# A change to a kernel

A Trainium2 kernel in raw Bass. Each change is traced through the code before it is run; then its result is given, and at the end why.

## The inputs

From the reference program:

~~~python
D_MODEL = 1024
BATCH = 1
SEQ = 256
DEPTH = 2
GRID_W = 64
CTX_LEN = 256
HEAD_DIM = 64
BRANCH_WIDTH = D_MODEL // 2
N_BRANCH = 4
DIFF_HEADS = BRANCH_WIDTH // (2 * HEAD_DIM)
NA_HEADS = BRANCH_WIDTH // HEAD_DIM
NA_KH = 8
NA_KW = 16
GQA_Q_HEADS = BRANCH_WIDTH // HEAD_DIM
GQA_KV_HEADS = 2
SWA_Q_HEADS = BRANCH_WIDTH // HEAD_DIM
SWA_KV_HEADS = 2
SWA_WINDOW = 128
Q_BLOCK = 128
D_FF = ((8 * D_MODEL // 3 + 255) // 256) * 256
FFN_RES_WEIGHT = 0.5
ROPE_THETA = 10000.0
NORM_EPS = 1e-6
N_MOD = 9
kernel_name = "hybrid_gated_branch_dit_block"
_drawn_inputs = setup_inputs
def setup_inputs(seed: int = 0) -> dict:
    key = jax.random.key(seed)
    ks = jax.random.split(key, 20)
    _, in_width = _segments()
    f32 = jnp.float32
    def w(k, shape, fan_in, mult=1.0):
        return jax.random.normal(k, shape, f32) * (mult * fan_in ** -0.5)
    def gain(k, shape):
        return 1.0 + 0.05 * jax.random.normal(k, shape, f32)
    return {
        "x": jax.random.normal(ks[0], (BATCH, SEQ, D_MODEL), f32),
        "c": jax.random.normal(ks[1], (BATCH, D_MODEL), f32),
        "ctx": jax.random.normal(ks[2], (BATCH, CTX_LEN, D_MODEL), f32),
        "c_ctx": jax.random.normal(ks[3], (D_MODEL,), f32),
        "w_mod": w(ks[4], (DEPTH, D_MODEL, N_MOD * D_MODEL), D_MODEL, 0.5),
        "b_mod": 0.02 * jax.random.normal(ks[5], (DEPTH, N_MOD * D_MODEL), f32),
        "norm_gain": gain(ks[6], (DEPTH, 6, D_MODEL)),
        "ffn_w_gate": w(ks[7], (DEPTH, 2, D_MODEL, D_FF), D_MODEL),
        "ffn_w_up": w(ks[8], (DEPTH, 2, D_MODEL, D_FF), D_MODEL),
        "ffn_w_down": w(ks[9], (DEPTH, 2, D_FF, D_MODEL), D_FF),
        "w_in": w(ks[10], (DEPTH, D_MODEL, in_width), D_MODEL),
        "w_branch": w(ks[11], (DEPTH, N_BRANCH, BRANCH_WIDTH, D_MODEL), BRANCH_WIDTH),
        "w_out": w(ks[12], (DEPTH, D_MODEL, D_MODEL), D_MODEL),
        "diff_lambda": 0.1 * jax.random.normal(ks[13], (DEPTH, 4, HEAD_DIM), f32),
        "diff_subln": gain(ks[14], (DEPTH, 2 * HEAD_DIM)),
        "na_bias": 0.1 * jax.random.normal(ks[15], (DEPTH, NA_HEADS, 2 * NA_KH - 1, 2 * NA_KW - 1), f32),
        "qk_norm": gain(ks[16], (DEPTH, 2, HEAD_DIM)),
        "sink": 0.5 * jax.random.normal(ks[17], (DEPTH, SWA_Q_HEADS), f32),
    }
def setup_inputs(seed=0):
    import zlib
    import numpy as np
    out = dict(_drawn_inputs(seed))
    spreads = {}
    factors = {'diff_lambda': 4.549,
     'diff_subln': 2.866,
     'na_bias': 32.311,
     'qk_norm': 8.0,
     'sink': 63.607}
    for name, (base, spread) in spreads.items():
        noise = np.random.default_rng([zlib.crc32(name.encode()), seed]).standard_normal(out[name].shape)
        drawn = base * np.exp(spread * noise) if base else spread * noise
        out[name] = jnp.asarray(drawn.astype(out[name].dtype))
    for name, factor in factors.items():
        out[name] = (out[name] * factor).astype(out[name].dtype)
    return out
~~~

## The kernel

This version passes the check below. Parts that the changes do not touch are left out, as marked.

~~~python
import math
from contextlib import ExitStack
import numpy as np
import concourse.bass as bass
from concourse import mybir
F32 = mybir.dt.float32
F32R = mybir.dt.float32r
ALU = mybir.AluOpType
ACT = mybir.ActivationFunctionType
AX = mybir.AxisListType
P = 128
D = 1024
DEPTH = 2
S_X = 256
S_C = 256
S_ALL = S_X + S_C
GRID_W = 64
HD = 64
KT = D // P
BW = D // 2
BT = BW // P
FF = ((8 * D // 3 + 255) // 256) * 256
FT = FF // P
N_MOD = 9
MODT = N_MOD * KT
# ... lines 26 to 30 left out
UNIT = 8 * P
SLOTS = 4
AHEAD = 2
DOWN_K = (6, 5, 6, 5)
DOWN_WIDTH = max(DOWN_K) * P
MOD_FIRST = 2 * KT
BRANCHES = "ABCD"
N_K = {"A": BT, "B": BT, "C": 1, "D": 1}
SMALL = {}
_at = 0
for _name, _w in (("c", KT * 2), ("b_mod", DEPTH * MODT * 2), ("gain", DEPTH * 6 * KT), ("lam", DEPTH * 4 * HD),
                  ("subln", DEPTH), ("qk_gain", DEPTH * 2), ("sink", DEPTH * 8), ("cos", S_X), ("sin", S_X),
                  ("ident", P), ("pairs", P), ("mask", 2 * 2 * P)):
# ... lines 44 to 69 stand in the diff
    def at(self, k):
        return self.base + k
# ... lines 72 to 74 left out
    def new(self, name, total):
        if name not in self.sems:
            self.sems[name] = self.ctx.enter_context(self.nc.semaphore(name))
            self.counts[name] = 0
        s = Signal(self.sems[name], self.counts[name])
        self.counts[name] += total
        return s
def past(k):
    return not isinstance(k, int) or k > 0
def repeat(eng, count, body):
    body(0)
    if count == 2:
        body(1)
# ... lines 88 to 95 stand in the diff
        del slab
        def place(name, shape, dt, at):
            return nc.alloc_sbuf_tensor_at(name, [P] + shape, dt, offset=start + at)
        KB = 1024
        at = 0
        raw = [place(f"raw{i}", [8, P], F32, at + 4 * KB * i) for i in range(SLOTS)]
        w_low = [place(f"w_low{i}", [8, P], F32R, at + 4 * KB * i) for i in range(SLOTS)]
        at += 16 * KB
        w_high = place("w_high", [SLOTS, 8, P], F32R, at); at += 16 * KB
# ... lines 105 to 107 left out
        h = place("h", [KT, S_ALL], F32, at); at += 16 * KB
        big = at; at += 88 * KB
        acc_at = at; at += 16 * KB
        smalls = place("smalls", [SMALL_W], F32, at); at += (SMALL_W * 4 + 31) // 32 * 32
# ... lines 112 to 120 stand in the diff
        stat = place("stat", [2, 6, 2], F32, at); at += 96
        lam = place("lam", [DEPTH, 8], F32, at); at += DEPTH * 32
        eps = place("eps", [2], F32, at); at += 32
        assert start + at <= nc.sbuf_usable_end, (start + at, nc.sbuf_usable_end)
# ... lines 125 to 136 left out
        pt_high = place("pt_high", [2, 4 * P], F32R, at_mix + 48 * KB)
        pt_low = place("pt_low", [2, 4 * P], F32R, at_mix + 52 * KB)
        prob = place("prob", [2, 2, S_ALL], F32, at_mix + 56 * KB)
        gate = place("gate", [KT, S_ALL], F32, at_mix + 64 * KB)
# ... lines 141 to 148 stand in the diff
            w //= n
            return smalls[:, a + layer * w:a + (layer + 1) * w]
        def smv(name, layer=0, n=1, pattern=None, **k):
            v = sm(name, layer, n)
            return v.rearrange(pattern, **k) if pattern else v
# ... lines 154 to 156 left out
        b_mod = smv("b_mod", pattern="p (t s) -> p t s", s=2)
        signals = Signals(nc, ctx)
        loaded = signals.new("inputs_loaded", 32)
        landed = [signals.new(f"weights_landed{i}", 0) for i in range(SLOTS)]
        high_made = signals.new("weights_high_made", 0)
        low_made = signals.new("weights_low_made", 0)
        used = signals.new("weights_used", 0)
# ... lines 164 to 168 left out
        def fetch(sp, n, width, j):
            if not isinstance(n, int) or n >= SLOTS:
                sp.wait_ge(used.sem, n - SLOTS + 1)
            src = weights[n, :, 0:width] if isinstance(n, int) else weights[bass.ds(n, 1), :, 0:width].rearrange("a p w -> (a p) w")
            sp.dma_start(raw[j][:, 0:width // P].rearrange("p a b -> p (a b)"), src).then_inc(landed[j].sem, 16)
        def split_high(act, n, n0, width=8):
            s = n0 % SLOTS
            act.wait_ge(landed[s].sem, (n0 // SLOTS + 1) * 16 + (n - n0) * (16 // SLOTS))
            act.activation(w_high[:, s, 0:width], raw[s][:, 0:width], ACT.Copy).then_inc(high_made.sem, 1)
        def split_low(dve, n, n0, width=8):
            dve.wait_ge(high_made.sem, n + 1)
            s = n0 % SLOTS
            dve.tensor_tensor(w_low[s][:, 0:width], raw[s][:, 0:width],
                              w_high[:, s, 0:width], ALU.subtract).then_inc(low_made.sem, 1)
        def product(pe, n, n0, outs, x_high, x_low, first=True, last=True, before=None):
            s = n0 % SLOTS
            pe.wait_ge(high_made.sem, n + 1)
            for o, terms in outs:
                for a, (w, x) in enumerate(terms):
                    if before:
                        before(x)
                    pe.matmul(o, w_high[:, s, w], x_high(x), start=first and a == 0, stop=False)
                    pe.matmul(o, w_high[:, s, w], x_low(x), start=False, stop=False)
            pe.wait_ge(low_made.sem, n + 1)
            for o, terms in outs:
                for a, (w, x) in enumerate(terms):
                    done = pe.matmul(o, w_low[s][:, w], x_high(x), start=False, stop=last and a == len(terms) - 1)
            done.then_inc(used.sem, 1)
# ... lines 197 to 223 stand in the diff
            def scalar(self, act): pass
            def vector(self, dve): pass
# ... lines 226 to 261 stand in the diff
                    dl = smv("lam", l, DEPTH, "p (a b d) -> p a b d", a=2, b=2)
                    prod = tmp[:, l, 0:2 * HD].rearrange("p (a d) -> p a d", a=2)
                    dve.tensor_tensor(prod, dl[:, :, 0], dl[:, :, 1], ALU.mult).then_inc(st.sem, 1)
                    dve.wait_ge(st.sem, st.at(5 * l + 1))
                    dve.tensor_reduce(lam[:, l, 0:2], prod, AX.X, ALU.add).then_inc(st.sem, 1)
                    dve.tensor_scalar(lam[:, l, 6:7], smv("subln", l, DEPTH), 1.0 - lam_init, None, ALU.mult).then_inc(st.sem, 1)
                    dve.wait_ge(self.lam_exp.sem, self.lam_exp.at(l + 1))
# ... lines 269 to 274 stand in the diff
            def __init__(self, layer, j, T, h_ready):
                self.l, self.j, self.T, self.h_ready = layer, j, T, h_ready
                self.shift = layer * MODT + 3 * j * KT
# ... lines 278 to 299 left out
            def tensor(self, pe):
                for k in range(KT):
                    pe.wait_ge(self.squared.sem, self.squared.at(k + 1))
                    if self.l == 0 and self.j == 0 and k == 0:
                        pe.wait_ge(ones_set.sem, ones_set.at(1))
# ... lines 305 to 311 stand in the diff
                d.then_inc(self.derived.sem, 1)
                dve.wait_ge(self.derived.sem, self.derived.at(1))
                dve.wait_ge(self.rstd_steps.sem, self.rstd_steps.at(2))
                def scale(k):
                    if past(k - 1):
                        dve.wait_ge(self.ready.sem, self.ready.at(k - 1))
# ... lines 318 to 322 left out
                for k in range(KT):
# ... lines 324 to 330 left out
                    i.then_inc(self.ready.sem, 1)
        def make_rstd(act, source, count, steps, total, into, scale, step=0):
            act.wait_ge(source.sem, source.at(count))
            act.activation(into, total, ACT.Ln, scale=scale, bias=eps[:, 0:1]).then_inc(steps.sem, 1)
            act.wait_ge(steps.sem, steps.at(step + 1))
            act.activation(into, into, ACT.Exp, scale=-0.5).then_inc(steps.sem, 1)
# ... lines 337 to 345 stand in the diff
            def tensor(self, pe):
                def two_tiles(i):
                    for f in range(2):
# ... lines 349 to 373 stand in the diff
                T = self.T
                def two_tiles(i):
# ... lines 376 to 385 stand in the diff
                        dve.tensor_tensor(hid[:, f, 0:T], silu_g[:, f, 0:T], ps[:, 2 * f + 1, 0:T], ALU.mult).then_inc(self.steps.sem, 1)
                        dve.wait_ge(self.steps.sem, self.steps.at(2 * t + 1))
                        dst_h = hid_high[:, bass.ds(t, 1), 0:T].rearrange("p a t -> p (a t)")
                        dst_l = hid_low[:, bass.ds(t, 1), 0:T].rearrange("p a t -> p (a t)")
# ... lines 390 to 398 stand in the diff
                self.added = signals.new("square_added", KT)
            def take(self, act, m, b):
                T = self.T
                act.activation(y[:, bass.ds(m, 1), 0:T].rearrange("p a t -> p (a t)"), ps[:, b, 0:T], ACT.Copy)
                if past(m - 1):
                    act.wait_ge(self.added.sem, self.added.at(m - 1))
                act.activation(sq[:, b, 0:T], ps[:, b, 0:T], ACT.Square).then_inc(self.copied.sem, 1)
            def add(self, dve, m, b):
                T = self.T
                dve.wait_ge(self.copied.sem, self.copied.at(m + 1))
                if isinstance(m, int) and m == 0:
                    dve.tensor_copy(ssq[:, 0:T], sq[:, b, 0:T]).then_inc(self.added.sem, 1)
                else:
                    if past(m):
                        dve.wait_ge(self.added.sem, self.added.at(m))
                    dve.tensor_tensor(ssq[:, 0:T], ssq[:, 0:T], sq[:, b, 0:T], ALU.add).then_inc(self.added.sem, 1)
        class Down(Result):
# ... lines 416 to 429 stand in the diff
                    body(i, False)
                if self.last:
                    body(KT // 2 - 1, True)
            def tensor(self, pe):
                pe.wait_ge(self.hidden.ready.sem, self.hidden.ready.at(FT))
                def two_rows(i, last):
# ... lines 436 to 475 stand in the diff
                self.derived = signals.new("post_derived", 1)
# ... lines 477 to 480 left out
            def tensor(self, pe):
                pe.wait_ge(self.result.added.sem, self.result.added.at(KT))
                pe.matmul(ps[:, 7, 0:self.T], ones[:, :], ssq[:, 0:self.T], start=True, stop=True).then_inc(self.summed.sem, 1)
            def scalar(self, act):
# ... lines 485 to 491 stand in the diff
                                                 op0=ALU.mult, op1=ALU.mult)
# ... lines 493 to 505 left out
                for k in range(KT):
# ... lines 507 to 509 left out
                    dve.tensor_tensor(h[:, k, 0:self.T], h[:, k, 0:self.T], tmp[:, k % 2, 0:self.T], ALU.add).then_inc(self.h_ready.sem, 1)
        class Branch(Stage):
            def __init__(self, layer, index, T, norm, before):
# ... lines 513 to 524 left out
                follows = BRANCHES[index + 1] if index + 1 < len(BRANCHES) else None
# ... lines 526 to 592 left out
            def first_projections(self, pe):
                W = [self.T] * BT + [S_ALL] * 2 * self.nk
                n1 = STARTS[self.l, "Aproj"]
                def four(i, base):
                    for c in range(4):
                        n = n1 + base + c
                        if past(4 * i + base + c - 1):
                            pe.wait_ge(self.projected.sem, self.projected.at(4 * i + base + c - 1))
                        w = W[base + c]
                        product(pe, n + 4 * i, n, [(ps[:, 6 + c % 2, 0:w], [(k, k) for k in range(KT)])],
                                lambda k: u_high[:, k, 0:w], lambda k: u_low[:, k, 0:w],
                                before=(lambda k: pe.wait_ge(self.norm.ready.sem, self.norm.ready.at(k + 1))) if base + c == 0 else None)
                four(0, 0)
                repeat(pe, 2, lambda i: four(i, BT))
            def window_unit(self, pe, w):
                kind, t, W = self.window[w]
# ... lines 609 to 625 left out
            def tensor(self, pe):
# ... lines 627 to 636 left out
                for kind, c, _ in self.carriers():
# ... lines 638 to 641 left out
                    for i in self.head_items(c):
# ... lines 643 to 647 left out
                        W = self.prep[i][1]
# ... lines 649 to 672 left out
                def mix(j):
# ... lines 674 to 686 left out
                for j in range(J):
                    a, z = self.share[j]
                    half = (a + z + 1) // 2
# ... lines 690 to 705 left out
            def window_taken(self, act, w):
                kind, t, W = self.window[w]
# ... lines 708 to 715 left out
            def head_norm(self, act, i):
                W = self.prep[i][1]
# ... lines 718 to 720 left out
            def head_square(self, act, i):
                slot, W, _, _ = self.prep[i]
# ... lines 723 to 730 left out
            def scalar(self, act):
                b, T, J = self.b, self.T, self.J
                if not self.before:
                    n1 = STARTS[self.l, "Aproj"]
                    W = [T] * BT + [S_ALL] * 2 * self.nk
                    act.wait_ge(h_saved.sem, h_saved.at(16 * (self.l + 1)))
                    def four(i, base):
                        for c in range(4):
                            n = n1 + base + c
                            split_next(act, split_high, n + 4 * i, n)
                            act.wait_ge(used.sem, n + 4 * i + 1)
                            slot = 4 * i + base + c
                            w = W[base + c]
                            act.activation(proj[:, bass.ds(slot, 1), 0:w].rearrange("p a t -> p (a t)"), ps[:, 6 + c % 2, 0:w], ACT.Copy)\
                                .then_inc(self.projected.sem, 1)
# ... lines 746 to 797 left out
                for j in range(J):
                    a, z = self.share[j]
                    half = (a + z + 1) // 2
# ... lines 801 to 841 left out
            def head_scale(self, dve, i):
                slot, W, _, _ = self.prep[i]
# ... lines 844 to 863 left out
            def vector(self, dve):
                b, T, J = self.b, self.T, self.J
                if not self.before:
                    n1 = STARTS[self.l, "Aproj"]
                    def four(i):
                        for c in range(4):
                            split_next(dve, split_low, n1 + c + 4 * i, n1 + c)
# ... lines 871 to 894 left out
                def row_max(j):
                    t, q, key, nkeys = self.steps[j]
                    both = ps[:, 0:2]
# ... lines 898 to 922 left out
                def scale_probs(j):
                    nkeys = self.steps[j][3]
                    st = stat[:, j % 2]
                    total = st[:, 2]
                    dve.wait_ge(self.expd.sem, self.expd.at(j + 1))
                    if b == "D":
                        dve.tensor_tensor(st[:, 5], st[:, 2], st[:, 4], ALU.add).then_inc(self.sums.sem, 1)
                        dve.wait_ge(self.sums.sem, self.sums.at(3 * j + 2))
                        total = st[:, 5]
# ... lines 932 to 950 left out
                def low_of_out(j):
                    t, q, _, _ = self.steps[j]
# ... lines 953 to 966 left out
                for j in range(J):
                    a, z = self.share[j]
                    half = (a + z + 1) // 2
# ... lines 970 to 990 left out
            def pool(self, pool):
                if not self.before:
                    pool.wait_ge(self.norm.ready.sem, self.norm.ready.at(KT))
                    pool.dma_start(h_kept, h[:, :, :]).then_inc(h_saved.sem, 16)
                if self.roped:
                    for i, (slot, W, hi, lo) in enumerate(self.prep):
                        x = proj[:, slot, 0:S_X]
                        pool.wait_ge(self.shuffled.sem, self.shuffled.at(i + 1))
                        pool.tensor_tensor(x, x, sm("cos"), ALU.mult).then_inc(self.cosined.sem, 1)
                if self.b == "B":
                    pool.wait_ge(self.before.sub_low.sem, self.before.sub_low.at(BT))
                    for j in range(8):
                        if past(j - 1):
                            pool.wait_ge(self.masked.sem, self.masked.at(j - 1))
                        pool.dma_start(na_bias[:, j % 2], na_rows[self.l, j]).then_inc(bias_landed[j % 2].sem, 16)
                if self.index == 3:
                    pool.wait_ge(self.part_low.sem, self.part_low.at(len(self.prep)))
                    pool.wait_ge(self.v_turned.sem, self.v_turned.at(4))
                    pool.dma_start(h[:, :, :], h_kept).then_inc(h_back.sem, 16)
        class Merge(Stage):
# ... lines 1011 to 1027 left out
            def vector(self, dve):
                for c in range(BT):
# ... lines 1030 to 1032 left out
                    for m in (2 * c, 2 * c + 1):
                        dve.wait_ge(self.high.sem, self.high.at(m + 1))
                        dve.scalar_tensor_tensor(out=a_low[:, m, 0:self.T], in0=acc[:, m, 0:self.T], scalar=0.5, in1=a_high[:, m, 0:self.T],
                                                 op0=ALU.mult, op1=ALU.subtract).then_inc(self.low.sem, 1)
# ... lines 1037 to 1071 stand in the diff
            last = layer == DEPTH - 1
            for j in range(3):
                T = S_ALL if j < 2 or not last else S_X
                norm = Norm(layer, j, T, h_ready)
# ... lines 1076 to 1093 left out
        if stop:
            del stages[stop:]
# ... lines 1096 to 1117 stand in the diff
            sp.wait_ge(stored.sem, 16 * KT)
        @block.gpsimd
        def _(pool):
# ... lines 1121 to 1125 left out
        def _(act):
# ... lines 1127 to 1132 left out
        def _(dve):
            for n in range(AHEAD):
                split_low(dve, n, n)
            dve.wait_ge(loaded.sem, loaded.at(32))
# ... lines 1137 to 1139 left out
        def _(pe):
            pe.wait_ge(ones_set.sem, ones_set.at(2))
            pe.wait_ge(loaded.sem, loaded.at(32))
# ... lines 1143 to 1147 left out
    seg, at = {}, 0
# ... lines 1149 to 1153 left out
def k8(w):
    n = w.shape[1] // P
    return w.reshape(KT, P, n, P).transpose(2, 1, 0, 3).reshape(n, P, UNIT)
def lay_out(inp):
# ... lines 1158 to 1183 stand in the diff
                k0 = 0
# ... lines 1185 to 1191 stand in the diff
        for i, b in enumerate(BRANCHES.lower()):
            q, wb = w_in[:, seg[b + "_q"]], a["w_branch"][l, i]
# ... lines 1194 to 1198 left out
        put(projections[0])
        for i in range(4):
            put(gates[i])
# ... lines 1202 to 1208 stand in the diff
    s["c"] = np.stack([a["c"][0].reshape(KT, P), a["c_ctx"].reshape(KT, P)], -1).transpose(1, 0, 2)
    s["b_mod"] = np.broadcast_to(a["b_mod"].reshape(DEPTH * MODT, P).T[:, :, None], (P, DEPTH * MODT, 2))
    s["gain"] = a["norm_gain"].reshape(DEPTH, 6, KT, P).transpose(3, 0, 1, 2)
# ... lines 1212 to 1220 left out
    part, half, fr = row // 32, row % 32 // 16, row % 16
# ... lines 1222 to 1228 left out
    small = np.concatenate([np.asarray(s[name]).reshape(P, w).astype(f) for name, (_, w) in SMALL.items()], 1)
# ... lines 1230 to 1232 left out
    r0, c0 = np.clip(r - kh // 2, 0, rows - kh), np.clip(c - NA_KW // 2, 0, GRID_W - NA_KW)
    inside = ((r[None] >= r0[:, None]) & (r[None] < r0[:, None] + kh) & (c[None] >= c0[:, None]) & (c[None] < c0[:, None] + NA_KW))
    dr = np.where(inside, r[None] - r[:, None] + NA_KH - 1, 0)
# ... lines 1236 to 1242 stand in the diff
    nc = bacc.Bacc("TRN2", target_bir_lowering=False, num_devices=1)
    arrays, args = {}, []
# ... lines 1245 to 1248 left out
    args.append(nc.dram_tensor("h_kept", (P, KT, S_ALL), F32, kind="Internal").ap())
# ... lines 1250 to 1254 left out
~~~

## The check

Each version is built for the chip and then run in the instruction-level simulator with its race detector on. The run must end, and the outputs must be finite and agree with the reference within bounds. A version can fail by a data race, a semaphore race, a deadlock, NaN or inf, wrong values, a read of memory that it has not written, or a refusal by the build. The simulator fills memory that was never written with NaN and refuses most reads of bytes that still belong to an earlier tile.

## Change 1, to the kernel above

~~~diff
--- before.py
+++ after.py
@@ -44,26 +44,26 @@
     SMALL[_name] = (_at, _w)
     _at += _w
 SMALL_W = _at
-def layer_units(layer):
-    out = [("mod", 0, MOD_FIRST if layer == 0 else 0)]
-    out += [("up0", 2 * FT, 2 * FT if layer == 0 else 0), ("down0", 4 * KT, 2 * KT if layer == 0 else 0)]
-    out += [("Aproj", 3 * BT, 0)]
+def layer_units():
+    out = [("up0", 2 * FT), ("down0", 4 * KT), ("Aproj", 3 * BT)]
     for b, follows in zip(BRANCHES, BRANCHES[1:] + " "):
-        out += [(b + "window", KT + (BT + 2 * N_K[follows] if follows in BRANCHES else 0), 0), (b + "mix", BT, 0)]
-    out += [("out", KT, KT if layer == DEPTH - 1 else 0)]
-    out += [("up2", 2 * FT, 2 * FT if layer == 0 else 0), ("down2", 4 * KT, 2 * KT if layer == 0 else 0)]
-    return out
-STRETCHES = [("mod",), ("up0",), ("down0",), ("Aproj",) + tuple(b + kind for b in BRANCHES for kind in ("window", "mix")) + ("out",),
+        out += [(b + "window", KT + (BT + 2 * N_K[follows] if follows in BRANCHES else 0)), (b + "mix", BT)]
+    return out + [("out", KT), ("up2", 2 * FT), ("down2", 4 * KT)]
+def unit_starts():
+    at, starts = 0, {}
+    for layer in range(DEPTH):
+        for name, n in layer_units():
+            starts[layer, name] = at
+            at += n
+    return starts, at
+STRETCHES = [("up0",), ("down0",), ("Aproj",) + tuple(b + kind for b in BRANCHES for kind in ("window", "mix")) + ("out",),
              ("up2",), ("down2",)]
-def unit_starts():
-    at, tile, starts, tiles = 0, 0, {}, {}
-    for layer in range(DEPTH):
-        for name, n, n_mod in layer_units(layer):
-            starts[layer, name], tiles[layer, name] = at, (tile if n_mod else None)
-            at += n + n_mod
-            tile += n_mod
-    assert tile == DEPTH * MODT
-    return starts, tiles, at
+MOD_BESIDE = {"up0": 2, "down0": 2, "up2": 2, "down2": 3}
+MOD_START, _at = {}, MOD_FIRST
+for _name, _tiles in (("up0", FT), ("down0", KT), ("up2", FT), ("down2", KT)):
+    MOD_START[_name] = _at
+    _at += MOD_BESIDE[_name] * _tiles
+assert _at == DEPTH * MODT
 class Signal:
     def __init__(self, sem, base):
         self.sem, self.base = sem, base
@@ -88,8 +88,8 @@
     elif count > 2:
         with eng.Fori(1, count) as i:
             body(i)
-def build(nc, tokens, small, weights, na_rows, h_kept, out, stop=None):
-    STARTS, MOD_TILES, N_UNITS = unit_starts()
+def build(nc, tokens, small, weights, w_mod, na_rows, h_kept, out, stop=None):
+    STARTS, N_UNITS = unit_starts()
     with ExitStack() as ctx:
         start = (nc.sbuf_base + 31) // 32 * 32
         slab = ctx.enter_context(nc.sbuf_tensor("slab", [P, 207 * 256 - 40], F32))
@@ -112,9 +112,10 @@
         mod = place("mod", [DEPTH * MODT, 2], F32, at); at += DEPTH * MODT * 8
         pre = place("pre", [3 * DEPTH, KT, 2], F32, at); at += 3 * DEPTH * KT * 8
         post = place("post", [3 * DEPTH, KT, 2], F32, at); at += 3 * DEPTH * KT * 8
-        c_split = place("c_split", [KT, 4], F32R, at); at += KT * 16
+        silu_c = place("silu_c", [KT, 2], F32, at); at += KT * 8
         sq = place("sq", [2, S_ALL], F32, at); at += 4 * KB
         rstd = place("rstd", [2, S_ALL], F32, at)
+        ssq = place("ssq", [S_ALL], F32, at + 2 * KB)
         na_bias = place("na_bias", [2, 2, S_X], F32, at); at += 4 * KB
         tmp = place("tmp", [2, S_ALL], F32, at); at += 4 * KB
         ones = place("ones", [P], F32, at); at += 512
@@ -141,8 +142,8 @@
         acc = place("acc", [KT, S_ALL], F32, acc_at)
         silu_g = place("silu_g", [2, S_ALL], F32, acc_at)
         hid = place("hid", [2, S_ALL], F32, acc_at + 4 * KB)
-        ssq = place("ssq", [S_ALL], F32, acc_at + 8 * KB)
-        silu_c = place("silu_c", [KT, 2], F32, acc_at)
+        mod_first = place("mod_first", [MOD_FIRST, 8, P], F32, big)
+        mod_raw = [place(f"mod_raw{i}", [8, P], F32, acc_at + 8 * KB + i * 4 * KB) for i in range(2)]
         ps = ctx.enter_context(nc.psum_tensor("ps", [P, 8, 512], F32))
         def sm(name, layer=0, n=1):
             a, w = SMALL[name]
@@ -197,27 +198,31 @@
         def split_next(act_or_dve, f, n, n0, width=8):
             if n0 + AHEAD < N_UNITS:
                 f(act_or_dve, n + AHEAD, n0 + AHEAD, width)
-        mod_part = signals.new("mod_part_added", 0)
+        mod_landed = [signals.new(f"mod_landed{i}", 0) for i in range(2)]
+        mod_used = signals.new("mod_used", 0)
         mod_added = signals.new("mod_added", 0)
-        c_parts = signals.new("c_parts", 2)
-        def mod_unit(pe, n, n0, pair, c):
-            bank, r = 4 + c // 2, c % 2
-            s = n0 % SLOTS
-            if r == 0 and past(pair - 1):
-                pe.wait_ge(mod_added.sem, pair - 1)
-            for part, w in ((high_made, w_high[:, s]), (low_made, w_low[s])):
-                pe.wait_ge(part.sem, n + 1)
-                for k in range(KT):
-                    done = pe.matmul(ps[:, bank, 4 * r:4 * r + 4], w[:, k], c_split[:, k], start=part is high_made and k == 0,
-                                     stop=part is low_made and k == KT - 1)
-            done.then_inc(used.sem, 1)
-        def mod_take(dve, n, pair, half):
-            tiles = bass.ds(2 * pair, 2)
-            z = ps[:, 4 + half, 0:8].rearrange("p (r c) -> p r c", c=4)
-            dve.wait_ge(used.sem, n + 1)
-            dve.tensor_tensor(mod[:, tiles], z[:, :, 0:2], b_mod[:, tiles], ALU.add).then_inc(mod_part.sem, 1)
-            dve.wait_ge(mod_part.sem, pair + 1)
-            dve.tensor_tensor(mod[:, tiles], z[:, :, 2:4], mod[:, tiles], ALU.add).then_inc(mod_added.sem, 1)
+        c_silu = signals.new("c_silu", 1)
+        def mod_fetch(pool, q, q0):
+            if isinstance(q, int) and q < MOD_FIRST + 2:
+                pool.wait_ge(mod_used.sem, MOD_FIRST)
+            else:
+                pool.wait_ge(mod_used.sem, q - 1)
+            src = w_mod[q] if isinstance(q, int) else w_mod[bass.ds(q, 1)].rearrange("a p w -> (a p) w")
+            pool.dma_start(mod_raw[q0 % 2][:, :, :].rearrange("p a b -> p (a b)"), src).then_inc(mod_landed[q0 % 2].sem, 16)
+        def mod_unit(pe, q, q0, w, c, half, behind):
+            if c == 0 and (not isinstance(q, int) or q >= 2 * behind):
+                pe.wait_ge(mod_added.sem, q - behind)
+            for k in range(KT):
+                done = pe.matmul(ps[:, 4 + half, 2 * c:2 * c + 2], w[:, k], silu_c[:, k], start=k == 0, stop=k == KT - 1)
+            done.then_inc(mod_used.sem, 1)
+        def mod_beside(pe, q, q0, c, half):
+            pe.wait_ge(mod_landed[q0 % 2].sem, 16 * ((q0 - MOD_FIRST) // 2 + 1) + (q - q0) * 8)
+            mod_unit(pe, q, q0, mod_raw[q0 % 2], c, half, 2)
+        def mod_take(dve, q, count, half):
+            dve.wait_ge(mod_used.sem, q + count)
+            tiles = bass.ds(q, count)
+            dve.tensor_tensor(mod[:, tiles], ps[:, 4 + half, 0:2 * count].rearrange("p (r s) -> p r s", s=2), b_mod[:, tiles], ALU.add)\
+                .then_inc(mod_added.sem, count)
         stages = []
         class Stage:
             def tensor(self, pe): pass
@@ -226,36 +231,22 @@
             def pool(self, pool): pass
         class Modulation(Stage):
             def __init__(self):
-                self.c_silu = signals.new("c_silu", 1)
+                self.landed = [signals.new(f"mod_first_landed{i}", 0) for i in range(MOD_FIRST // 4)]
                 self.lam_steps = signals.new("lam_steps", 5 * DEPTH)
                 self.lam_exp = signals.new("lam_exp", DEPTH)
             def tensor(self, pe):
-                pe.wait_ge(c_parts.sem, c_parts.at(2))
-                def four(i):
-                    for c in range(4):
-                        mod_unit(pe, 4 * i + c, c, 2 * i + c // 2, c)
-                repeat(pe, MOD_FIRST // 4, four)
+                pe.wait_ge(c_silu.sem, c_silu.at(1))
+                for q in range(MOD_FIRST):
+                    if q % 4 == 0:
+                        pe.wait_ge(self.landed[q // 4].sem, 16)
+                    mod_unit(pe, q, q, mod_first[:, q], q % 4, q // 4 % 2, 4)
             def scalar(self, act):
                 act.wait_ge(loaded.sem, loaded.at(32))
-                act.activation(silu_c[:, :, :], smv("c", pattern="p (k s) -> p k s", s=2), ACT.Silu).then_inc(self.c_silu.sem, 1)
-                def four(i):
-                    for c in range(4):
-                        split_next(act, split_high, 4 * i + c, c)
-                repeat(act, MOD_FIRST // 4, four)
+                act.activation(silu_c[:, :, :], smv("c", pattern="p (k s) -> p k s", s=2), ACT.Silu).then_inc(c_silu.sem, 1)
                 for l in range(DEPTH):
                     act.wait_ge(self.lam_steps.sem, self.lam_steps.at(5 * l + 3))
                     act.activation(lam[:, l, 2:4], lam[:, l, 0:2], ACT.Exp).then_inc(self.lam_exp.sem, 1)
             def vector(self, dve):
-                dve.wait_ge(self.c_silu.sem, self.c_silu.at(1))
-                dve.tensor_copy(c_split[:, :, 0:2], silu_c[:, :, :]).then_inc(c_parts.sem, 1)
-                dve.wait_ge(c_parts.sem, c_parts.at(1))
-                dve.tensor_tensor(c_split[:, :, 2:4], silu_c[:, :, :], c_split[:, :, 0:2], ALU.subtract).then_inc(c_parts.sem, 1)
-                def four(i):
-                    for c in range(4):
-                        split_next(dve, split_low, 4 * i + c, c)
-                        if c % 2:
-                            mod_take(dve, 4 * i + c, 2 * i + c // 2, c // 2)
-                repeat(dve, MOD_FIRST // 4, four)
                 st = self.lam_steps
                 for l in range(DEPTH):
                     lam_init = 0.8 - 0.6 * math.exp(-0.3 * l)
@@ -269,6 +260,8 @@
                     dve.tensor_tensor(lam[:, l, 4:5], lam[:, l, 3:4], lam[:, l, 2:3], ALU.subtract).then_inc(st.sem, 1)
                     dve.wait_ge(st.sem, st.at(5 * l + 4))
                     dve.tensor_scalar(lam[:, l, 5:6], lam[:, l, 4:5], -lam_init, None, ALU.add).then_inc(st.sem, 1)
+                for q in range(0, MOD_FIRST, 4):
+                    mod_take(dve, q, 4, q // 4 % 2)
         def segments(T):
             return [(0, 0, S_X)] + ([(1, S_X, S_ALL)] if T > S_X else [])
         class Norm(Stage):
@@ -305,7 +298,7 @@
                     pe.matmul(ps[:, 7, 0:self.T], ones[:, :], sq[:, k % 2, 0:self.T], start=k == 0, stop=k == KT - 1)\
                         .then_inc(self.summed.sem, 1)
             def vector(self, dve):
-                dve.wait_ge(mod_added.sem, (self.shift + 2 * KT) // 2)
+                dve.wait_ge(mod_added.sem, self.shift + 2 * KT)
                 for s in range(2):
                     d = dve.scalar_tensor_tensor(out=pre[:, 3 * self.l + self.j, :, s], in0=mod[:, self.shift + KT:self.shift + 2 * KT, s], scalar=1.0,
                                                  in1=gain_of[self.l][:, 2 * self.j], op0=ALU.add, op1=ALU.mult)
@@ -337,9 +330,7 @@
         class Hidden(Stage):
             def __init__(self, layer, j, T, norm):
                 self.n0, self.T, self.norm = STARTS[layer, f"up{j}"], T, norm
-                self.tile0 = MOD_TILES[layer, f"up{j}"]
-                self.hosts = self.tile0 is not None
-                self.stride = 2 if self.hosts else 1
+                self.mod0 = MOD_START[f"up{j}"] if layer == 0 else None
                 self.silu = signals.new("silu_ready", FT)
                 self.steps = signals.new("hidden_steps", 2 * FT)
                 self.ready = signals.new("hidden_ready", FT)
@@ -349,25 +340,25 @@
                         if past(2 * i + f - 1):
                             pe.wait_ge(self.ready.sem, self.ready.at(2 * i + f - 1))
                         for g in range(2):
-                            n0 = self.n0 + (2 * f + g) * self.stride
+                            n0 = self.n0 + 2 * f + g
                             first = isinstance(i, int) and f == 0 and g == 0
-                            product(pe, n0 + 4 * self.stride * i, n0, [(ps[:, 2 * f + g, 0:self.T], [(k, k) for k in range(KT)])],
+                            product(pe, n0 + 4 * i, n0, [(ps[:, 2 * f + g, 0:self.T], [(k, k) for k in range(KT)])],
                                     lambda k: u_high[:, k, 0:self.T], lambda k: u_low[:, k, 0:self.T],
                                     before=(lambda k: pe.wait_ge(self.norm.ready.sem, self.norm.ready.at(k + 1))) if first else None)
-                            if self.hosts:
-                                mod_unit(pe, n0 + 8 * i + 1, n0 + 1, self.tile0 // 2 + 2 * i + f, 2 * f + g)
+                            if self.mod0:
+                                q0 = self.mod0 + 2 * f + g
+                                mod_beside(pe, q0 + 4 * i, q0, g, f)
                 repeat(pe, FT // 2, two_tiles)
             def scalar(self, act):
                 def two_tiles(i):
                     for f in range(2):
                         for g in range(2):
-                            n0 = self.n0 + (2 * f + g) * self.stride
-                            for e in range(self.stride):
-                                split_next(act, split_high, n0 + 4 * self.stride * i + e, n0 + e)
+                            n0 = self.n0 + 2 * f + g
+                            split_next(act, split_high, n0 + 4 * i, n0)
                             if g == 0:
                                 if past(2 * i + f - 1):
                                     act.wait_ge(self.ready.sem, self.ready.at(2 * i + f - 1))
-                                act.wait_ge(used.sem, n0 + 4 * self.stride * i + 1)
+                                act.wait_ge(used.sem, n0 + 4 * i + 1)
                                 act.activation(silu_g[:, f, 0:self.T], ps[:, 2 * f, 0:self.T], ACT.Silu).then_inc(self.silu.sem, 1)
                 repeat(act, FT // 2, two_tiles)
             def vector(self, dve):
@@ -376,10 +367,9 @@
                     for f in range(2):
                         t = 2 * i + f
                         for g in range(2):
-                            n0 = self.n0 + (2 * f + g) * self.stride
-                            for e in range(self.stride):
-                                split_next(dve, split_low, n0 + 4 * self.stride * i + e, n0 + e)
-                        dve.wait_ge(used.sem, n0 + 4 * self.stride * i + 1)
+                            n0 = self.n0 + 2 * f + g
+                            split_next(dve, split_low, n0 + 4 * i, n0)
+                        dve.wait_ge(used.sem, n0 + 4 * i + 1)
                         dve.wait_ge(self.silu.sem, self.silu.at(t + 1))
                         if past(t - 1):
                             dve.wait_ge(self.ready.sem, self.ready.at(t - 1))
@@ -390,9 +380,16 @@
                         dve.tensor_copy(dst_h, hid[:, f, 0:T]).then_inc(self.steps.sem, 1)
                         dve.wait_ge(self.steps.sem, self.steps.at(2 * t + 2))
                         dve.tensor_tensor(dst_l, hid[:, f, 0:T], dst_h, ALU.subtract).then_inc(self.ready.sem, 1)
-                        if self.hosts:
-                            mod_take(dve, n0 + 8 * i + 1, self.tile0 // 2 + t, f)
+                        if self.mod0:
+                            mod_take(dve, self.mod0 + 2 * t, 2, f)
                 repeat(dve, FT // 2, two_tiles)
+            def pool(self, pool):
+                def two_tiles(i):
+                    for c in range(4):
+                        mod_fetch(pool, self.mod0 + c + 4 * i, self.mod0 + c)
+                if self.mod0:
+                    pool.wait_ge(self.norm.ready.sem, self.norm.ready.at(1))
+                    repeat(pool, FT // 2, two_tiles)
         class Result(Stage):
             def result_signals(self):
                 self.copied = signals.new("y_squared", KT)
@@ -416,14 +413,11 @@
             def __init__(self, layer, j, T, hidden):
                 self.n0, self.T, self.hidden = STARTS[layer, f"down{j}"], T, hidden
                 self.last = self.n0 + 4 * KT == N_UNITS
-                self.tile0 = MOD_TILES[layer, f"down{j}"]
-                self.hosts = self.tile0 is not None
-                self.row_units = 6 if self.hosts else 4
-                self.kinds = (0, 1, None, 2, 3, None) if self.hosts else (0, 1, 2, 3)
+                self.mod0, self.mods = (MOD_START[f"down{j}"] if layer == 0 else None), MOD_BESIDE[f"down{j}"]
                 self.result_signals()
-            def width(self, e):
-                e += AHEAD
-                return 8 if e >= self.row_units or self.kinds[e] is None else DOWN_WIDTH // P
+            def width(self, part):
+                part += AHEAD
+                return DOWN_WIDTH // P if part < 4 else 8
             def rows(self, eng, body):
                 body(0, False)
                 with eng.Fori(1, KT // 2 - self.last) as i:
@@ -436,40 +430,44 @@
                     for r in range(2):
                         if past(2 * i + r - 1):
                             pe.wait_ge(self.copied.sem, self.copied.at(2 * i + r - 1))
-                        for e, part in enumerate(self.kinds):
-                            n0 = self.n0 + self.row_units * r + e
-                            n = n0 + 2 * self.row_units * i
-                            if part is None:
-                                mod_unit(pe, n, n0, self.tile0 // 2 + 2 * i + r, 2 * r + e // 3)
-                                continue
-                            k0 = sum(DOWN_K[:part])
-                            product(pe, n, n0, [(ps[:, r, 0:self.T], [(w, k0 + w) for w in range(DOWN_K[part])])],
+                        k0 = 0
+                        for part, nk in enumerate(DOWN_K):
+                            n0 = self.n0 + 4 * r + part
+                            product(pe, n0 + 8 * i, n0, [(ps[:, r, 0:self.T], [(w, k0 + w) for w in range(nk)])],
                                     lambda k: hid_high[:, k, 0:self.T], lambda k: hid_low[:, k, 0:self.T],
                                     first=part == 0, last=part == 3)
+                            k0 += nk
+                            if self.mod0 and part < self.mods:
+                                q0 = self.mod0 + r * self.mods + part
+                                mod_beside(pe, q0 + 2 * self.mods * i, q0, part, r)
                 self.rows(pe, two_rows)
             def scalar(self, act):
                 def two_rows(i, last):
                     for r in range(2):
-                        for e in range(self.row_units):
-                            n0 = self.n0 + self.row_units * r + e
-                            n = n0 + 2 * self.row_units * i
-                            if not (last and r == 1 and e >= self.row_units - AHEAD):
-                                split_high(act, n + AHEAD, n0 + AHEAD, self.width(e))
-                        act.wait_ge(used.sem, n + 1 - self.hosts)
+                        for part in range(4):
+                            n0 = self.n0 + 4 * r + part + AHEAD
+                            if not (last and r == 1 and part >= 4 - AHEAD):
+                                split_high(act, n0 + 8 * i, n0, self.width(part))
+                        act.wait_ge(used.sem, self.n0 + 4 * r + 8 * i + 4)
                         self.take(act, 2 * i + r, r)
                 self.rows(act, two_rows)
             def vector(self, dve):
                 def two_rows(i, last):
                     for r in range(2):
-                        for e in range(self.row_units):
-                            n0 = self.n0 + self.row_units * r + e
-                            n = n0 + 2 * self.row_units * i
-                            if not (last and r == 1 and e >= self.row_units - AHEAD):
-                                split_low(dve, n + AHEAD, n0 + AHEAD, self.width(e))
+                        for part in range(4):
+                            n0 = self.n0 + 4 * r + part + AHEAD
+                            if not (last and r == 1 and part >= 4 - AHEAD):
+                                split_low(dve, n0 + 8 * i, n0, self.width(part))
                         self.add(dve, 2 * i + r, r)
-                        if self.hosts:
-                            mod_take(dve, n, self.tile0 // 2 + 2 * i + r, r)
+                        if self.mod0:
+                            mod_take(dve, self.mod0 + self.mods * (2 * i + r), self.mods, r)
                 self.rows(dve, two_rows)
+            def pool(self, pool):
+                def two_rows(i):
+                    for c in range(2 * self.mods):
+                        mod_fetch(pool, self.mod0 + c + 2 * self.mods * i, self.mod0 + c)
+                if self.mod0:
+                    repeat(pool, KT // 2, two_rows)
         class Residual(Stage):
             def __init__(self, layer, j, T, result):
                 self.l, self.j, self.T, self.result = layer, j, T, result
@@ -485,7 +483,7 @@
                 make_rstd(act, self.summed, 1, self.rstd_steps, ps[:, 7, 0:self.T], rstd[:, 0, 0:self.T], 1.0 / D)
             def vector(self, dve):
                 g = self.l * MODT + (3 * self.j + 2) * KT
-                dve.wait_ge(mod_added.sem, (g + KT) // 2)
+                dve.wait_ge(mod_added.sem, g + KT)
                 for s in range(2):
                     d = dve.scalar_tensor_tensor(out=post[:, 3 * self.l + self.j, :, s], in0=mod[:, g:g + KT, s],
                                                  scalar=1.0 if self.j == 1 else 0.5, in1=gain_of[self.l][:, 2 * self.j + 1],
@@ -1037,35 +1035,26 @@
         class Out(Result):
             def __init__(self, layer, T, merge):
                 self.n0, self.T, self.merge = STARTS[layer, "out"], T, merge
-                self.tile0 = MOD_TILES[layer, "out"]
-                self.hosts = self.tile0 is not None
-                self.stride = 2 if self.hosts else 1
                 self.result_signals()
             def tensor(self, pe):
                 for m in range(KT):
                     if past(m - 1):
                         pe.wait_ge(self.copied.sem, self.copied.at(m - 1))
-                    n = self.n0 + m * self.stride
+                    n = self.n0 + m
                     product(pe, n, n, [(ps[:, m % 2, 0:self.T], [(k, k) for k in range(KT)])],
                             lambda k: a_high[:, k, 0:self.T], lambda k: a_low[:, k, 0:self.T],
                             before=(lambda k: pe.wait_ge(self.merge.low.sem, self.merge.low.at(k + 1))) if m == 0 else None)
-                    if self.hosts:
-                        mod_unit(pe, n + 1, n + 1, (self.tile0 + m) // 2, m % 4)
             def scalar(self, act):
                 for m in range(KT):
-                    n = self.n0 + m * self.stride
-                    for e in range(self.stride):
-                        split_next(act, split_high, n + e, n + e)
+                    n = self.n0 + m
+                    split_next(act, split_high, n, n)
                     act.wait_ge(used.sem, n + 1)
                     self.take(act, m, m % 2)
             def vector(self, dve):
                 for m in range(KT):
-                    n = self.n0 + m * self.stride
-                    for e in range(self.stride):
-                        split_next(dve, split_low, n + e, n + e)
+                    n = self.n0 + m
+                    split_next(dve, split_low, n, n)
                     self.add(dve, m, m % 2)
-                    if self.hosts and m % 2:
-                        mod_take(dve, n + 1, (self.tile0 + m) // 2, m % 4 // 2)
         h_ready = None
         stages.append(Modulation())
         for layer in range(DEPTH):
@@ -1096,22 +1085,28 @@
         block = ctx.enter_context(nc.Block())
         @block.sync
         def _(sp):
+            sp.dma_start(smalls[:, :], small).then_inc(loaded.sem, 16)
             sp.dma_start(h[:, :, :], tokens).then_inc(loaded.sem, 16)
-            sp.dma_start(smalls[:, :], small).then_inc(loaded.sem, 16)
+            for n in range(MOD_FIRST):
+                if n < SLOTS:
+                    fetch(sp, n, UNIT, n)
+                if n % 4 == 0:
+                    src = w_mod[n:n + 4].rearrange("a p w -> p a w")
+                    sp.dma_start(mod_first[:, n:n + 4].rearrange("p a b c -> p a (b c)"), src).then_inc(stages[0].landed[n // 4].sem, 16)
             for layer in range(DEPTH):
                 for stretch in STRETCHES:
                     n = STARTS[layer, stretch[0]]
-                    count = sum(u + m for name, u, m in layer_units(layer) if name in stretch)
+                    count = sum(u for name, u in layer_units() if name in stretch)
                     down = stretch[0].startswith("down")
-                    hosts = MOD_TILES[layer, stretch[0]] is not None
-                    period = 12 if down and hosts else SLOTS
-                    def step(i, n=n, down=down, hosts=hosts, period=period):
-                        for c in range(period):
-                            narrow = down and c % (6 if hosts else 4) in ((3, 4) if hosts else (2, 3))
-                            fetch(sp, n + c + period * i, DOWN_WIDTH if narrow else UNIT, (n + c) % SLOTS)
-                    assert n % SLOTS == 0 and count % period == 0
-                    if count:
-                        repeat(sp, count // period, step)
+                    def four(i, n=n, down=down):
+                        for c in range(SLOTS):
+                            fetch(sp, n + c + SLOTS * i, DOWN_WIDTH if down and c % 4 >= AHEAD else UNIT, (n + c) % SLOTS)
+                    assert n % SLOTS == 0 and count % SLOTS == 0
+                    if n == 0:
+                        with sp.Fori(1, count // SLOTS) as i:
+                            four(i)
+                    else:
+                        repeat(sp, count // SLOTS, four)
             for k in range(KT):
                 sp.wait_ge(h_ready.sem, h_ready.at(k + 1))
                 sp.dma_start(out[:, k], h[:, k, 0:S_X]).then_inc(stored.sem, 16)
@@ -1158,26 +1153,19 @@
     a = {k: np.asarray(v) for k, v in inp.items()}
     f = np.float32
     tokens = np.concatenate([a["x"][0], a["ctx"][0]]).T.reshape(KT, P, S_ALL).transpose(1, 0, 2)
-    starts, tiles, total = unit_starts()
+    _, total = unit_starts()
     weights = np.zeros((total, P, UNIT), f)
     n = 0
-    w_mod = np.concatenate([k8(w) for w in a["w_mod"]])
     seg = segments_of_w_in()
-    def put(units, where=None, own=1):
+    def put(units):
         nonlocal n
-        tile = tiles[where] if where else None
-        for i, unit in enumerate(units):
+        for unit in units:
             weights[n, :, :unit.shape[-1]] = unit
             n += 1
-            if tile is not None and i % own == own - 1:
-                weights[n] = w_mod[tile]
-                tile, n = tile + 1, n + 1
-    weights[:MOD_FIRST] = w_mod[:MOD_FIRST]
-    n = MOD_FIRST
     for l in range(DEPTH):
         def ffn(j):
             both = np.stack([k8(a["ffn_w_gate"][l, j]), k8(a["ffn_w_up"][l, j])], 1)
-            put(both.reshape(2 * FT, P, UNIT), (l, f"up{2 * j}"))
+            put(both.reshape(2 * FT, P, UNIT))
             w = a["ffn_w_down"][l, j].reshape(FT, P, KT, P)
             units = []
             for m in range(KT):
@@ -1185,7 +1173,7 @@
                 for nk in DOWN_K:
                     units.append(w[k0:k0 + nk, :, m].transpose(1, 0, 2).reshape(P, nk * P))
                     k0 += nk
-            put(units, (l, f"down{2 * j}"), own=2)
+            put(units)
         ffn(0)
         w_in = a["w_in"][l]
         projections, gates, mixes = [], [], []
@@ -1202,7 +1190,7 @@
             if i < 3:
                 put(projections[i + 1])
             put(mixes[i])
-        put(k8(a["w_out"][l]), (l, "out"))
+        put(k8(a["w_out"][l]))
         ffn(1)
     assert n == total
     s = {}
@@ -1236,7 +1224,7 @@
     dc = np.where(inside, c[None] - c[:, None] + NA_KW - 1, 0)
     na = np.where(inside, a["na_bias"][:, :, dr, dc], f(MASKED))
     na = na.reshape(DEPTH, 4, 2, 2, P, S_X).transpose(0, 1, 3, 4, 2, 5).reshape(DEPTH, 8, P, 2, S_X)
-    return {"tokens": tokens, "small": small, "weights": weights, "na_rows": na}
+    return {"tokens": tokens, "small": small, "weights": weights, "w_mod": np.concatenate([k8(w) for w in a["w_mod"]]), "na_rows": na}
 def kernel(**inputs):
     import concourse.bacc as bacc
     from concourse.bass_utils import run_bass_kernel_spmd
~~~

### Trace

1. Hunks in order.
   - `layer_units`/`unit_starts`: modulation tiles leave the weight stream. `MOD_BESIDE` and `MOD_START` give tile numbers.
   - Buffers: `c_split` goes, and `silu_c` gets its own bytes. `ssq` moves to `rstd`+2 KB, `mod_first` goes at `big`, and `mod_raw0/1` go at `acc_at`+8 and +12 KB.
   - Semaphores: `mod_landed0/1`, `mod_used`, and `mod_added` now counted in tiles. New `mod_fetch`, `mod_unit`, `mod_beside`, `mod_take`; all but `mod_fetch` use PSUM banks 4 and 5.
   - `Modulation`: fp32 from `mod_first`, four tiles per bank. `Norm`/`Residual`: waits in tiles.
   - `Hidden`, `Down`: `stride` and `row_units` removed, units beside products, and `pool` methods added. `Out`: hosts nothing.
   - sync block: load order, four first DMAs, Fori from 1. Host: `w_mod` becomes its own array.

2. Counts. FT=22, KT=8, MODT=72, MOD_FIRST=16. Starts are up0 16, down0 16+44=60, up2 60+16=76, down2 76+44=120, end 120+24=144=DEPTH*MODT, so the assert holds. Every start is nonzero, so `if self.mod0` is true exactly in layer 0. Weight units: up0 44, down0 32, middle stretch 12+(20+14+14+8)+16+8=92, up2 44, down2 32. All are divisible by 4, so starts 0, 44, 76, 168, 212, 244 satisfy `n % SLOTS == 0`.

3. Sync stream. Units 0..3 are fetched with no wait. Does `Fori(1, 11)` skip a unit? It begins at n=4 with `used >= 1`, and only the stretch with n==0 takes this branch. Down widths: `c % 4 >= AHEAD` narrows parts 2 and 3. `width(part)` gives 6 for part+2 < 4 and 8 otherwise, so parts 0 and 1 of the next row are split at 8 from a full fetch. These agree. ACT's row wait `n0+4r+8i+4` is the fourth unit of row r.

4. `mod_first` is 16*8*128*4 = 64 KB inside the 88 KB `big`. Its writers are four sync DMAs, each with its own `landed[q//4]`; PE waits for 16 on each at q=0,4,8,12. The host slice `a p w -> p a w` matches `[P,4,1024]`. Later `hid_high` writes on VectorE may land there. VectorE's last Modulation take waits `mod_used >= 16`, which is after every PE read.

5. Modulation banks. q=0..3 go to bank 4, 4..7 to bank 5, 8..11 to bank 4 and 12..15 to bank 5. With behind=4, q=8 waits `mod_added >= 4` and q=12 waits 8. VectorE's takes come after the lambda steps, which depend only on ACT; ACT does `silu_c` and the exps without PE. No cycle. Each unit's `start=k == 0` clears the bits of the whole bank, and the Trainium skill's PSUM page says data is kept; the previous column pair is already complete, so its values stand.

6. Change of `behind` at up0. q=16 (bank 4) waits `mod_added >= 14`. Additions arrive in fours, so this is met at 16, after q=8..11 were read. q=18 (bank 5) waits 16; q=20 waits 18, after 16 and 17 were taken. Middle trip i=5: q=36 waits 34, and 34 means tiles up to 33 were taken. Last q=58 waits 56. down0: q=60 waits 58; bank 4 last held 56, 57. up2: q=76 waits 74.

7. down2 has three per row. Row 0: q=120 waits 118. Row 1: q=123 waits 121, reached only when row 0's take lifts the count from 120 to 123. Can this lock? PE first needs product part 0 of row 1, whose high and low were split during parts 2 of row 0. VectorE then does `add(0)`, which waits for ACT's copy, which waits only for `used` of row 0's four units, then the take, which waits `mod_used >= 123`. Neither needs PE's row 1, so PE goes on. Last row: q=141 waits 139, met at 141 (tiles 138..140 taken). It is stricter than needed, but live.

8. Pool fetches. q=16, 17 wait `mod_used >= 16`; q=18 waits 17, meaning tile 16 is finished, and both live in slot 0. In general q waits q-1, the end of tile q-2. Loop steps 4i, 4i and 6i keep the parity of `q0 % 2`. PE's threshold: q0=16 gives 16, q0=18 gives 32, q0=60 gives 16*23 (60 is the 23rd even tile), q0=121 gives 16*53; a step of 6 adds 48, three DMAs. Can a wait pass on partial completions of two DMAs, as the Trainium skill's DMA page warns for a shared semaphore? The next DMA on that slot is issued only after the earlier tile's matmul, so one per semaphore is in flight.

9. `mod_raw` against `acc`. `silu_g` takes bytes 0..4 KB and `hid` 4..8 KB; `mod_raw` 8..16 KB. After down0 the branches write `acc`. VectorE's final take waits `mod_used >= 76`, closing PE's reads, if VectorE is the writer; the write lines are left out, but any branch work also follows PE through the norm chain. For up2 the pool first waits `self.norm.ready.at(1)`, which follows Residual, `Out` and all of `merge.low`, thus every `acc` read in Merge. For up0 nothing older lies there.

10. `ssq` on `rstd[:,1]` and the second half of `na_bias`. Residual: PE sums `ssq`, then ACT writes `rstd[:, 0]` after `summed`; different bytes. `na_bias` is filled in branch B, long after down0's `ssq` was consumed and before Out's. The head norm lines are left out; Out's first `add` waits for `copied`, after Out's products, which need all of Merge. No live use crosses on the printed lines.

11. `silu_c` was previously transient; now it is read until down2. It has own bytes, written once, and PE waits `c_silu`. Space: `silu_c` uses 64 bytes where `c_split` used 128, and all other new buffers overlay, so the total falls. fp32 by fp32 matmul has the precedent `ones` by `sq`. `mod_take` has one PSUM input. The pool touches no PSUM.

12. Norm and Residual thresholds. Norm layer 0: 16, 40, 64; layer 1: 88, 112, 136. Residual: 24, 48, 72, then up to 144. Available: 16 after Modulation, 60 after up0, 76 before the branches, 144 after layer 0. Each is reached before VectorE blocks on it: Norm j=0 needs 16, Residual j=2 needs 72.

13. Pool order. up0, down0, then branch A's save of `h`. The last down0 fetch needs `mod_used >= 74`, which PE reaches without branch work. Branch D's `h_back` precedes up2's wait. No cycle.

14. Legality. `then_inc(mod_added.sem, count)` puts 2, 3 or 4 on a VectorE instruction. The Trainium skill's quick reference lists compute increments as 1; whether the builder refuses more is not shown. Can the values break a wait? All increments come from VectorE in order, and every threshold above was checked with jumps. A register-offset DMA on the pool resembles the sync one; the DMA page calls that path the more flexible.

15. Host. The `w_mod` dict order is tokens, small, weights, w_mod, na_rows, matching `build`; the loop that passes them is left out. `put` counts match the 488 units.

16. Weighing: no ordering gap or cycle appears. The riskiest new access is the pool's write into `mod_raw` over old `acc` bytes, closed by `norm.ready.at(1)` and `mod_used >= q - 1`. The remaining doubt is the compute increment above 1, which would be a build refusal. The forecast is a pass.

Verdict before the run: it passes the check (chance of passing: 81 in 100).

### Result

The version passed the check.

## Why change 1 passed

A near version failed with a semaphore race:

~~~text
SemaphoreRace: PE (I-8212) waits for semaphore $119 mod_first_landed >= 32, which can be met by SP (I-107) (incremented it to 32) and also by SP (I-109) (incremented it to 64): on hardware the wait may pass after either.
~~~

From that version to this one:

~~~diff
--- before.py
+++ after.py
@@ -232,5 +232,5 @@
         class Modulation(Stage):
             def __init__(self):
-                self.landed = signals.new("mod_first_landed", 0)
+                self.landed = [signals.new(f"mod_first_landed{i}", 0) for i in range(MOD_FIRST // 4)]
                 self.lam_steps = signals.new("lam_steps", 5 * DEPTH)
                 self.lam_exp = signals.new("lam_exp", DEPTH)
@@ -239,5 +239,5 @@
                 for q in range(MOD_FIRST):
                     if q % 4 == 0:
-                        pe.wait_ge(self.landed.sem, 16 * (q // 4 + 1))
+                        pe.wait_ge(self.landed[q // 4].sem, 16)
                     mod_unit(pe, q, q, mod_first[:, q], q % 4, q // 4 % 2, 4)
             def scalar(self, act):
@@ -1093,5 +1093,5 @@
                 if n % 4 == 0:
                     src = w_mod[n:n + 4].rearrange("a p w -> p a w")
-                    sp.dma_start(mod_first[:, n:n + 4].rearrange("p a b c -> p a (b c)"), src).then_inc(stages[0].landed.sem, 16)
+                    sp.dma_start(mod_first[:, n:n + 4].rearrange("p a b c -> p a (b c)"), src).then_inc(stages[0].landed[n // 4].sem, 16)
             for layer in range(DEPTH):
                 for stretch in STRETCHES:
~~~

The four loads into `mod_first` are the weak place. The sync queue issues them for n = 0, 4, 8, 12 with nothing waiting between them: the loop's only other work is `fetch` for n = 0 to 3, which does not wait either. So up to four of these DMAs are in flight together, and each adds 16.

The near version gave all four one semaphore, and PE waited for `16 * (q // 4 + 1)`. At q = 4 that is 32, the value in the message. The checker names I-107 (to 32) and I-109 (to 64) as two increments that can meet it. The deciding rule is the one behind the message: among DMAs that each add 16 to one semaphore, an increment that the wait did not count must be ordered after the wait or after the increments that it counted, and here neither holds. The Trainium skill's page "DMA: Bandwidth & Descriptors" gives the chip reason: engines finish independently, so a later DMA's early completions can fill the count while an earlier one has not landed. PE could then read unlanded parts of `mod_first`; that was not run on a chip.

Here `landed` is a list with one semaphore per block. `pe.wait_ge(self.landed[q // 4].sem, 16)` can only be met by the full 16 of that block's own DMA. The `mod_raw` loads do share two semaphores, but `pool.wait_ge(mod_used.sem, q - 1)` holds each load until tile q - 2, the slot's previous one, has been used.

The trace in hindsight. The forecast was right. Step 4 decided it by giving each of the four DMAs "its own `landed[q//4]`", and step 8 asked the partial-completion question for `mod_raw` and closed it with one DMA in flight per semaphore. Step 4 did not say what sharing would cost. The pass settles step 14's open doubt for the build and simulator: increments of 2, 3 and 4 on a VectorE instruction are accepted; on a chip that is not run. Steps 9, 10 and 15 leaned on left-out lines: the writers of `acc`, the head norm and the passing of arguments.

To carry over. When a change loads several blocks by DMAs issued with no wait between them and waits for them one by one, check that each in-flight DMA has its own semaphore, or that something waits for one DMA's data before the next is issued on it.
